# Input projection and depthwise convolution phase: half-length first convolutions, a new slot order at the end of each block pair, and a new schedule for loading and transposing the next block

A Trainium2 kernel in Tile, reviewed for correctness before it was run.

## The reference

~~~python
import jax, jax.numpy as jnp
from jax import lax
import numpy as np
D_MODEL = 1024
BATCH = 1
SEQ = 4096
DEPTH = 2
DEC_BATCH = 1
DEC_SEQ = 64
PAST_LEN = 256
CHUNK = 64
N_A = DEPTH // 2
N_B = DEPTH - N_A
D_CONV = D_MODEL
CONV_WIDTH = 31
N_HEADS = 16
N_KV_HEADS = 2
GROUP = N_HEADS // N_KV_HEADS
HEAD_DIM = 64
ATTN_DIM = N_HEADS * HEAD_DIM
KV_DIM = N_KV_HEADS * HEAD_DIM
WINDOW = 128
WINDOW_CHUNKS = WINDOW // CHUNK
EPS = 1e-6
NEG_INF = -1e30
kernel_name = 'streaming_conformer_swa_sink_yoco'
def rmsnorm(x, g):
    xf = x.astype(jnp.float32)
    y = xf * lax.rsqrt(jnp.mean(xf * xf, axis=-1, keepdims=True) + EPS)
    return (y * g.astype(jnp.float32)).astype(x.dtype)
def layernorm(x, g, b):
    xf = x.astype(jnp.float32)
    mu = jnp.mean(xf, axis=-1, keepdims=True)
    xc = xf - mu
    y = xc * lax.rsqrt(jnp.mean(xc * xc, axis=-1, keepdims=True) + EPS)
    return (y * g.astype(jnp.float32) + b.astype(jnp.float32)).astype(x.dtype)
def alibi_slopes():
    h = jnp.arange(1, N_HEADS + 1, dtype=jnp.float32)
    return (2.0 ** (-8.0 * h / N_HEADS)).reshape(N_KV_HEADS, GROUP)
def conformer_conv_layer(x, hist, pre_g, w_in, b_in, w_dw, b_dw, ln_g, ln_b, w_out, b_out, post_g):
    h = rmsnorm(x, pre_g)
    z = h @ w_in + b_in
    a, gl, gate = jnp.split(z, 3, axis=-1)
    u = a * jax.nn.sigmoid(gl)
    u_hist = jnp.concatenate([hist, u], axis=1)
    c = lax.conv_general_dilated(u_hist, w_dw[:, None, :], (1,), 'VALID',
                                 dimension_numbers=('NWC', 'WIO', 'NWC'),
                                 feature_group_count=D_CONV) + b_dw
    c = jax.nn.silu(layernorm(c, ln_g, ln_b)) * jax.nn.silu(gate)
    y = c @ w_out + b_out
    return x + rmsnorm(y, post_g), u_hist[:, -(CONV_WIDTH - 1):]
def sink_alibi_attention(q, k, v, q_pos, k_pos, sinks):
    s = jnp.einsum('bnqkgd,bnskd->bnkgqs', q.astype(jnp.float32) * (HEAD_DIM ** -0.5),
                   k.astype(jnp.float32))
    qp = q_pos[:, :, None]
    kp = k_pos[:, None, :]
    dist = jnp.abs(qp - kp).astype(jnp.float32)
    dchunk = qp // CHUNK - kp // CHUNK
    valid = (kp >= 0) & (dchunk >= 0) & (dchunk <= WINDOW_CHUNKS)
    s = s - alibi_slopes()[None, None, :, :, None, None] * dist[None, :, None, None]
    s = jnp.where(valid[None, :, None, None], s, NEG_INF)
    sink = sinks.astype(jnp.float32).reshape(N_KV_HEADS, GROUP)[None, None, :, :, None, None]
    m = jnp.maximum(jnp.max(s, axis=-1, keepdims=True), sink)
    p = jnp.exp(s - m)
    denom = jnp.sum(p, axis=-1, keepdims=True) + jnp.exp(sink - m)
    o = jnp.einsum('bnkgqs,bnskd->bnqkgd', p / denom, v.astype(jnp.float32))
    return o.astype(q.dtype)
def banded_context(k, v):
    B, T = k.shape[:2]
    nc = T // CHUNK
    pad = WINDOW_CHUNKS * CHUNK
    kp = jnp.pad(k, ((0, 0), (pad, 0), (0, 0), (0, 0))).reshape(B, nc + WINDOW_CHUNKS, CHUNK, N_KV_HEADS, HEAD_DIM)
    vp = jnp.pad(v, ((0, 0), (pad, 0), (0, 0), (0, 0))).reshape(B, nc + WINDOW_CHUNKS, CHUNK, N_KV_HEADS, HEAD_DIM)
    kb = jnp.concatenate([kp[:, j:j + nc] for j in range(WINDOW_CHUNKS + 1)], axis=2)
    vb = jnp.concatenate([vp[:, j:j + nc] for j in range(WINDOW_CHUNKS + 1)], axis=2)
    q_pos = jnp.arange(T, dtype=jnp.int32).reshape(nc, CHUNK)
    k_pos = ((jnp.arange(nc, dtype=jnp.int32)[:, None] - WINDOW_CHUNKS) * CHUNK
             + jnp.arange((WINDOW_CHUNKS + 1) * CHUNK, dtype=jnp.int32)[None, :])
    return kb, vb, q_pos, k_pos
def sample_context(k_all, v_all, n_new):
    L = k_all.shape[1]
    q_pos = (PAST_LEN + jnp.arange(n_new, dtype=jnp.int32))[None, :]
    k_pos = (PAST_LEN + n_new - L + jnp.arange(L, dtype=jnp.int32))[None, :]
    return k_all[:, None], v_all[:, None], q_pos, k_pos
def swa_layer(x, ctx, pre_g, w_in, sinks, w_out, post_g):
    kb, vb, q_pos, k_pos = ctx
    B, T = x.shape[:2]
    h = rmsnorm(x, pre_g)
    z = h @ w_in
    q, gate = jnp.split(z, 2, axis=-1)
    q = q.reshape(B, q_pos.shape[0], q_pos.shape[1], N_KV_HEADS, GROUP, HEAD_DIM)
    o = sink_alibi_attention(q, kb, vb, q_pos, k_pos, sinks).reshape(B, T, ATTN_DIM)
    y = (o * jax.nn.silu(gate)) @ w_out
    return x + rmsnorm(y, post_g)
def setup_inputs(seed: int = 0) -> dict:
    key = jax.random.key(seed)
    ks = jax.random.split(key, 24)
    f32 = jnp.float32
    def nrm(k, shape, scale):
        return jax.random.normal(k, shape, f32) * scale
    rows = min(WINDOW, PAST_LEN)
    return {
        'x_prompt': nrm(ks[0], (BATCH, SEQ, D_MODEL), 1.0),
        'x_sample': nrm(ks[1], (DEC_BATCH, DEC_SEQ, D_MODEL), 1.0),
        'state_conv': nrm(ks[2], (N_A, DEC_BATCH, CONV_WIDTH - 1, D_CONV), 0.5),
        'cache_k': nrm(ks[3], (DEC_BATCH, rows, N_KV_HEADS, HEAD_DIM), 1.0),
        'cache_v': nrm(ks[4], (DEC_BATCH, rows, N_KV_HEADS, HEAD_DIM), 1.0),
        'a_pre_g': 1.0 + nrm(ks[5], (N_A, D_MODEL), 0.05),
        'a_w_in': nrm(ks[6], (N_A, D_MODEL, 3 * D_CONV), D_MODEL ** -0.5),
        'a_b_in': nrm(ks[7], (N_A, 3 * D_CONV), 0.02),
        'a_w_dw': nrm(ks[8], (N_A, CONV_WIDTH, D_CONV), CONV_WIDTH ** -0.5),
        'a_b_dw': nrm(ks[9], (N_A, D_CONV), 0.02),
        'a_ln_g': 1.0 + nrm(ks[10], (N_A, D_CONV), 0.05),
        'a_ln_b': nrm(ks[11], (N_A, D_CONV), 0.02),
        'a_w_out': nrm(ks[12], (N_A, D_CONV, D_MODEL), D_CONV ** -0.5),
        'a_b_out': nrm(ks[13], (N_A, D_MODEL), 0.02),
        'a_post_g': 1.0 + nrm(ks[14], (N_A, D_MODEL), 0.05),
        'kv_g': 1.0 + nrm(ks[15], (D_MODEL,), 0.05),
        'w_kv': nrm(ks[16], (D_MODEL, 2 * KV_DIM), D_MODEL ** -0.5),
        'b_pre_g': 1.0 + nrm(ks[17], (N_B, D_MODEL), 0.05),
        'b_w_in': nrm(ks[18], (N_B, D_MODEL, 2 * ATTN_DIM), D_MODEL ** -0.5),
        'b_sinks': nrm(ks[19], (N_B, N_HEADS), 0.5),
        'b_w_out': nrm(ks[20], (N_B, ATTN_DIM, D_MODEL), ATTN_DIM ** -0.5),
        'b_post_g': 1.0 + nrm(ks[21], (N_B, D_MODEL), 0.05),
    }
def reference(x_prompt, x_sample, state_conv, cache_k, cache_v,
              a_pre_g, a_w_in, a_b_in, a_w_dw, a_b_dw, a_ln_g, a_ln_b, a_w_out, a_b_out, a_post_g,
              kv_g, w_kv, b_pre_g, b_w_in, b_sinks, b_w_out, b_post_g):
    def trunk(x, conv_hist, k_prefix, v_prefix):
        B, T = x.shape[:2]
        new_hist = []
        ctx = None
        k_all = None
        v_all = None
        for layer in range(DEPTH):
            if layer < N_A:
                i = layer
                x, h = conformer_conv_layer(x, conv_hist[i], a_pre_g[i], a_w_in[i], a_b_in[i],
                                            a_w_dw[i], a_b_dw[i], a_ln_g[i], a_ln_b[i],
                                            a_w_out[i], a_b_out[i], a_post_g[i])
                new_hist.append(h)
                if layer == N_A - 1:
                    kv = rmsnorm(x, kv_g) @ w_kv
                    k = kv[..., :KV_DIM].reshape(B, T, N_KV_HEADS, HEAD_DIM)
                    v = kv[..., KV_DIM:].reshape(B, T, N_KV_HEADS, HEAD_DIM)
                    if k_prefix is None:
                        k_all, v_all = k, v
                        ctx = banded_context(k, v)
                    else:
                        k_all = jnp.concatenate([k_prefix.astype(k.dtype), k], axis=1)
                        v_all = jnp.concatenate([v_prefix.astype(v.dtype), v], axis=1)
                        ctx = sample_context(k_all, v_all, T)
            else:
                j = layer - N_A
                x = swa_layer(x, ctx, b_pre_g[j], b_w_in[j], b_sinks[j], b_w_out[j], b_post_g[j])
        return x, jnp.stack(new_hist, axis=0), k_all[:, -WINDOW:], v_all[:, -WINDOW:]
    zero_hist = jnp.zeros((N_A, x_prompt.shape[0], CONV_WIDTH - 1, D_CONV), x_prompt.dtype)
    y_prompt, conv_p, k_p, v_p = trunk(x_prompt, zero_hist, None, None)
    y_sample, conv_s, k_s, v_s = trunk(x_sample, state_conv.astype(x_sample.dtype), cache_k, cache_v)
    return (y_prompt, y_sample, conv_p, conv_s, k_p, v_p, k_s, v_s)
_drawn_inputs = setup_inputs
def setup_inputs(seed=0):
    import zlib
    import numpy as np
    out = dict(_drawn_inputs(seed))
    spreads = {}
    factors = {'a_ln_b': 2.735, 'b_sinks': 3.232}
    for name, (base, spread) in spreads.items():
        noise = np.random.default_rng([zlib.crc32(name.encode()), seed]).standard_normal(out[name].shape)
        drawn = base * np.exp(spread * noise) if base else spread * noise
        out[name] = __import__('jax').numpy.asarray(drawn.astype(out[name].dtype))
    for name, factor in factors.items():
        out[name] = (out[name] * factor).astype(out[name].dtype)
    return out
~~~

## The kernel before

This version passed the check below.

Parts that the change does not touch are left out, as marked.

~~~python
from collections import deque
from contextlib import ExitStack
import numpy as np
import concourse.bass as bass
import concourse.tile as tile
from concourse import mybir
from concourse.masks import make_identity
from concourse._compat import with_exitstack
F16 = mybir.dt.float16
F32 = mybir.dt.float32
AF = mybir.ActivationFunctionType
ALU = mybir.AluOpType
PSUM = bass.MemoryType.PSUM
DRAM = bass.MemoryType.DRAM
P = 128
D = 1024
KB = D // P
G4 = P // 4
GF = D // 4
W31 = 31
HALO = W31 - 1
CH = 64
NH = 16
HD = 64
WIN = 128
EPS = 1e-6
SX = 16.0
SW = 64.0
SP = SX * SW
SQ = 4.0
SN = 512.0
TA = 512
TB = 256
KH = KB // 2
HN = 512
NSLOT = 13
POOL_TAPS = 11
SPLIT_FIRST = ("ps_gl_0_0", "ps_a_0_0", "ps_gl_1_0", "ps_a_1_0")
END_F = 0.7
SAMP_AT = 2
TC = 2 * TA
EARLY = 10
Y_SB = 10
LA_LAST = {36: -6, 39: -5, 43: -4}
LA_TAIL = ((), (-3,), (), (-2,), (), (-1,), (), ())
OA_TAIL = (1, 1, 1, 1, 1, 1, 1, 1)
LA_ORDER = (
    ("load", 6), ("loadg", 2), ("var", 3), ("sum1", 5), ("gate", 1), ("low", 1), ("center", 4), ("yadd", -1),
    ("silu", 2), ("sum2", 4), ("half0", 0), ("bcast", 3), ("yout", -1), ("mean", 5), ("half1", 0),
)
EARLY_D = 5.0
TAIL_D = 0.5
TAIL_P = 5.2
EARLY_P = 10.0
PER = 9.7
SHARE = (0.2, 0.1, 0.2, 0.1, 0.2, 0.2)
G_AT = 2
R_DW, R_DWB, R_LG, R_LB, R_BIN, R_HIST = 0, 31, 32, 33, 34, 37
NROW = R_HIST + HALO
# ... lines 60 to 65 left out
):
# ... lines 67 to 71 left out
    SEQ = x_p.shape[0]
    NS = x_s.shape[0]
    NT = SEQ + NS
    cpool = ctx.enter_context(tc.tile_pool(name="const", bufs=1))
    wpool = ctx.enter_context(tc.tile_pool(name="weights", bufs=1))
    dpool = ctx.enter_context(tc.tile_pool(name="scratch", bufs=1, space=DRAM))
    pst = ctx.enter_context(tc.tile_pool(name="ps", bufs=2, space=PSUM))
    def ps_mm(shape, name):
        return pst.tile(shape, F32, tag="mm", name=name, bufs=3)
    pcv, pacc = {}, {}
    def ps_cv(shape, name):
        return pcv["pool"].tile(shape, F32, tag="cv", name=name)
    def ps_s2(shape, name):
        return pst.tile(shape, F32, tag="s2", name=name, bufs=1)
    def blocks(sizes):
        out = []
        t = 0
        for n in sizes:
            out.append((t, n, x_p, y_p, t, False))
            t += n
        assert t == SEQ
        return out, (SEQ, NS, x_s, y_s, 0, True)
    ident = cpool.tile([P, P], F32, name="ident")
    make_identity(nc, ident)
    neghalf = cpool.tile([P, 1], F32, name="neghalf")
    nc.gpsimd.memset(neghalf, -0.5)
    gsc = cpool.tile([P, 3, KB], F32, name="gsc")
    fold = cpool.tile([P, P], F32, name="fold")
    c_scr = dpool.tile([KB, P, NT], F32, name="c_scr")
    g_scr = dpool.tile([KB, P, NT], F32, name="g_scr")
    u_scr = dpool.tile([KB, P, HALO + CH], F32, name="u_scr")
    x1_scr = dpool.tile([NT, D], F32, name="x1_scr")
    def slot(shape, dt, name):
        return wpool.tile(shape, dt, tag="w", name=name, bufs=NSLOT)
# ... lines 106 to 117 left out
    w_gt = Weight("w_gt")
    def split_weight(dst, src, st, kbs, c0, cn, dc0, gain, pool_hi=False, now=True, quads=False):
        if quads:
            src_v = src.rearrange("(g kb c) n -> g c kb n", g=4, c=G4)
# ... lines 122 to 128 left out
        def split():
            for i, kb in enumerate(kbs):
                hi = dst.at(0, kb, dc0, cn)
                lo = dst.at(1, kb, dc0, cn)
                sc = SW if gain is None else gsc[:, gain, kb : kb + 1]
                if pool_hi and i % 2:
                    nc.gpsimd.tensor_scalar(hi, st[:, i, :], scalar1=sc, scalar2=None, op0=ALU.mult)
                else:
# ... lines 137 to 143 left out
    def rstd_of(pool, ssq, np_, mul, add, name):
        r = pool.tile([P, 1], F32, tag="rr", name=name, bufs=6)
# ... lines 146 to 149 left out
        return r
    def mm3(out, wts, mov, low_last=False):
        n = len(wts)
        if low_last:
            for i in range(n):
                nc.tensor.matmul(out, wts[i][0], mov[i][0], start=i == 0, stop=False)
                nc.tensor.matmul(out, wts[i][0], mov[i][1], start=False, stop=False)
            for i in range(n):
                nc.tensor.matmul(out, wts[i][1], mov[i][0], start=False, stop=i == n - 1)
            return
        for i in range(n):
            wh, wl = wts[i]
            mh, ml = mov[i]
            nc.tensor.matmul(out, wh, mh, start=i == 0, stop=False)
            nc.tensor.matmul(out, wh, ml, start=False, stop=False)
            nc.tensor.matmul(out, wl, mh, start=False, stop=i == n - 1)
    def mm3_pair(out0, out1, wts, mov0, mov1):
        n = len(wts)
        for i in range(n):
            for wi, mi in ((0, 0), (0, 1), (1, 0)):
                for out, mov in ((out0, mov0), (out1, mov1)):
                    nc.tensor.matmul(
                        out, wts[i][wi], mov[i][mi], start=i == 0 and wi + mi == 0, stop=i == n - 1 and wi == 1
                    )
    def transpose_x(xh, n, hi, lo, half, name):
        ps = pst.tile([P, 4, P], F32, tag="tr", name=f"pst_{name}_{half}")
# ... lines 176 to 181 left out
    wk = ctx.enter_context(tc.tile_pool(name="wk", bufs=1))
    tn = ctx.enter_context(tc.tile_pool(name="tiny", bufs=1))
    sm = main_w.enter_context(tc.tile_pool(name="sm", bufs=2))
    ones = sm.tile([P, P], F32, tag="ones", name="ones", bufs=1)
    nc.gpsimd.memset(ones, 1.0 / D)
    pt = sm.tile([P, KB, NROW], F32, tag="pt", name="pt", bufs=1)
    wdw = pt[:, :, R_DW : R_DW + W31]
    def big(shape, dt, name):
        return wk.tile(shape, dt, tag="big", name=name, bufs=6)
    def quad(shape, dt, name):
        return wk.tile(shape, dt, tag="quad", name=name, bufs=8)
    ltiles = [(i * P, P, x_p, i * P) for i in range(SEQ // P)]
    ltiles.append((SEQ, NS, x_s, 0))
    def column_sum(src, n, name):
        s4 = sm.tile([P, 4, P], F32, tag="s4", name=f"s4_{name}", bufs=2)
# ... lines 197 to 200 left out
    L = [dict(t=t) for t in ltiles]
# ... lines 202 to 212 left out
    def ln_mean(ti):
        n = L[ti]["t"][1]
        L[ti]["mu"] = mu = pst.tile([P, 512], F32, tag="tr", name=f"mu_{ti}")
        nc.tensor.matmul(mu[:, :n], ones, L[ti]["s1"], start=True, stop=True)
    def ln_center(ti):
        n = L[ti]["t"][1]
# ... lines 219 to 230 left out
    def ln_var(ti):
        n = L[ti]["t"][1]
        var = L[ti]["mu"][:, 256:257]
        nc.tensor.matmul(var[:n], L[ti]["s2"], ones[:, 0:1], start=True, stop=True)
        r = sm.tile([P, 1], F32, tag="lnr", name=f"lnr_{ti}")
        nc.vector.tensor_scalar(r[:n], var[:n], scalar1=EPS, scalar2=None, op0=ALU.add)
        nc.gpsimd.tensor_tensor(out=r[:n], in0=r[:n], in1=neghalf[:n], op=ALU.pow)
        L[ti]["dg"] = dg = sm.tile([P, P], F32, tag="dg", name=f"dg_{ti}")
# ... lines 239 to 241 left out
    def ln_bcast(ti):
        n = L[ti]["t"][1]
        L[ti]["rb"] = rb = ps_s2([P, 512], f"rb_{ti}")
        nc.tensor.matmul(rb[:, :n], ones[:n, :], L[ti]["dg"][:n, :n], start=True, stop=True)
    def ln_silu(ti):
        n = L[ti]["t"][1]
# ... lines 248 to 252 left out
        for kb in range(KB):
            nc.scalar.activation(
                c[:, kb, :n], c[:, kb, :n], AF.Silu,
                scale=pt[:, kb, R_LG : R_LG + 1], bias=pt[:, kb, R_LB : R_LB + 1],
            )
    def ln_gate(ti):
# ... lines 259 to 270 left out
    def la_iter(ti, fns):
        def go(name, k):
            if name in fns and 0 <= k < len(L):
                fns[name](k)
        for name, ahead in LA_ORDER:
# ... lines 276 to 282 left out
    def pl_tile(tag, name):
        if rowv["early"] is None:
            return rowv["pool"].tile([P, D], F32, tag=tag, name=name)
# ... lines 286 to 294 left out
    def out_half(h):
        def run(ti):
# ... lines 297 to 304 left out
            if n < P:
# ... lines 306 to 310 left out
                return
            ps = (ps_cv if h and pcv else ps_mm)([P, 512], f"psy_{ti}_{h}")
            mm3(ps, wts, mov(h), True)
            L[ti]["ps"] = L[ti]["dst"] = L[ti].get("ps", ()) + (ps,)
        return run
    def y_add(ti):
        n = L[ti]["t"][1]
        dst = L[ti]["dst"]
        ssq = tn.tile([P, 2], F32, tag="ssqy", name=f"sy_{ti}", bufs=4)
# ... lines 320 to 341 left out
    def y_add_sb(ti):
# ... lines 343 to 348 left out
        ssq = tn.tile([P, 1], F32, tag="ssqy", name=f"sy_{ti}", bufs=4)
# ... lines 350 to 366 left out
    with ExitStack() as ph:
        pa = ph.enter_context(tc.tile_pool(name="pa", bufs=2, reuse_waits="tile"))
        pac = pacc["pool"] = ph.enter_context(tc.tile_pool(name="pac", bufs=1, space=PSUM))
        ba = pa.tile([P, KB], F32, tag="ba", name="ba", bufs=1)
        halo_p = pa.tile([P, KB, HALO], F32, tag="halo_p", name="halo_p", bufs=1)
        halo_s = pt[:, :, R_HIST : R_HIST + HALO]
        sizes = [TA] * (SEQ // TA)
        bl, sb = blocks(sizes)
        bl.append(sb)
        SB = len(bl) - 1
        def in_jobs(b):
            t0, T, xsrc, _, s0, samp = bl[b]
            hT = []
            def alloc():
                if samp:
                    hs = sm.tile([P, 4 * 4, NS], F16, tag="s4", name="hT_s", bufs=2)
                    hT.extend(hs[:, 4 * q : 4 * q + 4, :] for q in range(4))
                else:
                    hT.extend((big if b % 3 == 1 else quad)([P, 4, TA], F16, f"hT_{b}_{q}") for q in range(4))
            def mk(i):
                n = min(P, T - i * P)
                box = {}
                tk = slice(i * P, i * P + n)
                def load():
                    if b == 1:
                        tag = ("pacc", "pacc", "cout", "prod")[i]
                        box["x"] = pa.tile([P, TC], F32, tag=tag, name=f"x_{b}_{i}", bufs=1 + (i < 2))
# ... lines 394 to 396 left out
                def norm():
                    ssq = tn.tile([P, 1], F32, tag="ssqx", name=f"ssq_{b}_{i}", bufs=4)
                    junk = pa.tile([P, D], F16, tag="sig", name=f"junk_{b}_{i}")
# ... lines 400 to 413 left out
                return load, norm, (scale, tr(0), tr(1))
            loads, norms, trs = zip(*(mk(i) for i in range((T + P - 1) // P)))
            return hT, loads, norms, trs
        hT, loads, norms, trs = in_jobs(0)
# ... lines 418 to 420 left out
        ps = pst.tile([P, 4, P], F32, tag="tr", name="pst_apg")
# ... lines 422 to 425 left out
        def load_params():
# ... lines 427 to 435 left out
            for half in range(2):
                ps = pst.tile([P, 4, P], F32, tag="tr", name=f"pst_rows_{half}")
# ... lines 438 to 443 left out
            nc.vector.tensor_scalar_mul(ba, pt[:, :, R_BIN], SP)
            nc.vector.tensor_scalar_mul(wdw, wdw, 1.0 / SP)
            nc.vector.tensor_scalar_mul(halo_s, halo_s, SP)
        def load_gains():
# ... lines 448 to 450 left out
            nc.sync.dma_start(out=gr[:, G4:], in_=ins["b_pre_g"][0].rearrange("(q c) -> q c", c=G4))
            gt = rows[:, 2 * G4 : 4 * G4]
            nc.vector.transpose(gt, gr)
            gt = gt.rearrange("c (i g b) -> c i g b", i=2, g=4)
            for g in range(4):
                nc.vector.tensor_scalar_mul(gsc[g * G4 : g * G4 + G4, 1:3, :], gt[:, :, g, :], SW)
        a_w = ins["a_w_in"][0]
        def load_wa(dst, base, c0, cn):
            step = 1024 // cn
            for k0 in range(0, KB, step):
                st = big([P, step, cn], F32, "wst")
                split_weight(dst, a_w, st, list(range(k0, k0 + step)), base + c0, cn, c0, 0, True)
        def fetch_wa(dst, base, c0, cn):
            st = quad([P, KB, cn], F32, "wst")
            return split_weight(dst, a_w, st, list(range(KB)), base + c0, cn, c0, 0, True, False)
        def proj(hT, w, col, T, name):
            ps = ps_mm([P, TA], name)
            o = ps[:, :T]
            wts = [(w.at(0, kb, col, P), w.at(1, kb, col, P)) for kb in range(KB)]
# ... lines 470 to 475 left out
        def state_out(dst, halos):
            st = big([HALO, D], F32, "st_out")
            for half in range(2):
                ps = pst.tile([P, 4, P], F32, tag="tr", name=f"pst_st_{half}")
# ... lines 480 to 487 left out
            nc.sync.dma_start(out=dst, in_=st)
        dq, pq = deque(), deque()
        credit = {"d": 0.0, "p": 0.0}
        clock = {"slot": 0, "pacc": 0, "u": 0, "prod": 0}
        prods = slot([P, 2, TC], F32, "prods")
        LAG = 2
        def conv_jobs(b, j, u, T):
            t0 = bl[2 * b][0]
            cd = (T + 124) / 960.0
            cp = (2.5 * T + 190) / 1200.0
            box = {}
            def prod(k):
                def run():
                    if k == 0:
                        while clock["pacc"] >= 2:
                            force()
                        clock["pacc"] += 1
                        box["pacc"] = pa.tile([P, TC], F32, tag="pacc", name=f"pacc_{b}_{j}")
                    if k == 0:
                        dst = box["pacc"]
                    else:
                        clock["prod"] += 1
                        z = clock["prod"] % 3
                        dst = prods[:, z] if z < 2 else pa.tile([P, TC], F32, tag="prod", name=f"pr_{b}_{j}_{k}", bufs=1)
                    nc.scalar.activation(
                        dst[:, :T],
                        u[:, k : k + T],
                        AF.Identity,
                        scale=wdw[:, j, k : k + 1],
                        bias=pt[:, j, R_DWB : R_DWB + 1] if k == 0 else 0.0,
                    )
                    pacc = box["pacc"]
                    if k > 0:
                        nc.gpsimd.tensor_tensor(out=pacc[:, :T], in0=pacc[:, :T], in1=dst[:, :T], op=ALU.add)
                    if k == POOL_TAPS - 1:
                        box["ready"] = clock["slot"] + LAG
                return run
            def seed():
                box["acc"] = pac.tile([P, TC], F32, tag="acc", name=f"acc_{b}_{j}")
                k = POOL_TAPS
                nc.scalar.activation(
                    box["acc"][:, :T], u[:, k : k + T], AF.Identity, scale=wdw[:, j, k : k + 1], bias=0.0
                )
            def tap(k):
                def run():
                    acc = box["acc"]
                    nc.vector.scalar_tensor_tensor(
                        out=acc[:, :T], in0=u[:, k : k + T], scalar=wdw[:, j, k : k + 1], in1=acc[:, :T],
                        op0=ALU.mult, op1=ALU.add,
                    )
                return run
            def join():
                clock["pacc"] -= 1
                clock["u"] -= 1
                out = pa.tile([P, TC], F32, tag="cout", name=f"c_{b}_{j}", bufs=1)
                nc.vector.tensor_tensor(out=out[:, :T], in0=box["acc"][:, :T], in1=box["pacc"][:, :T], op=ALU.add)
                nc.sync.dma_start(out=c_scr[j, :, t0 : t0 + T], in_=out[:, :T])
            for k in range(POOL_TAPS):
                pq.append((cp if k else 0.0, prod(k), None))
            dq.append((0.0, seed, None))
# ... lines 548 to 550 left out
        def conv_s_steps(half):
            box = {}
            ks = slice(4 * half, 4 * half + 4)
            def load():
                us = box["us"] = sm.tile([P, 4, HALO + CH], F32, tag="s4", name=f"us_{half}", bufs=2)
                nc.sync.dma_start(out=us, in_=u_scr[ks].rearrange("k p t -> p k t"))
                box["acc"] = ps_s2([P, 4, CH], f"acc_s{half}")
            def tap(k):
                def run():
                    pr = sm.tile([P, 4, CH], F32, tag="s4", name=f"prs_{half}_{k}", bufs=2)
                    nc.gpsimd.tensor_tensor(
                        out=pr, in0=box["us"][:, :, k : k + CH],
                        in1=wdw[:, ks, k : k + 1].to_broadcast([P, 4, CH]), op=ALU.mult,
                    )
                    acc = box["acc"]
                    last = k == W31 - 1
                    dst = pr if last else acc
                    src = acc if k else pt[:, ks, R_DWB : R_DWB + 1].to_broadcast([P, 4, CH])
                    nc.vector.tensor_tensor(out=dst, in0=src, in1=pr, op=ALU.add)
                    if last:
                        nc.sync.dma_start(out=c_scr[ks, :, SEQ : SEQ + CH].rearrange("k p t -> p k t"), in_=dst)
                return run
            return [load] + [tap(k) for k in range(W31)]
        def pump(q, key, amount):
            credit[key] += amount
            while q and credit[key] > 0:
                cost, run, box = q[0]
                if box is not None and box.get("ready", 1 << 30) > clock["slot"]:
                    break
                q.popleft()
# ... lines 581 to 583 left out
        def force():
            cost, run, box = dq[0]
            if box is not None and box.get("ready") is None:
                pq.popleft()[1]()
            else:
                dq.popleft()
                run()
        def gate_slot(b, hT, j):
            t0, T = bl[b][:2]
            ps = proj(hT, w_gt, j * P, T, f"ps_gt_{b}_{j}")
            sg = pa.tile([P, TA], F32, tag="sig", name=f"sg_{b}_{j}")
            nc.scalar.activation(
                sg[:, :T], ps, AF.Silu, scale=1.0 / SP, bias=pt[:, j, R_BIN + 2 : R_BIN + 3]
            )
            nc.sync.dma_start(out=g_scr[j, :, t0 : t0 + T], in_=sg[:, :T])
        hT1, loads1, norms1, trs1 = in_jobs(1)
        def prep(norm, steps):
            norm()
            for fn in steps:
                fn()
        loads[1]()
        gl0 = fetch_wa(w_gl, D, 0, 128)
# ... lines 606 to 624 left out
        for g in range(4):
            wjobs.setdefault(6 * g + 1, []).append(lambda g=g: load_wa(w_gt, 2 * D, 256 * g, 256))
            if g < 3:
                wjobs.setdefault(12 * g + 7, []).append(lambda g=g: load_wa(w_gl, D, 256 * (g + 1), 256))
                wjobs.setdefault(12 * g + 8, []).append(lambda g=g: load_wa(w_a, 0, 256 * (g + 1), 256))
        def order(p):
            out = []
            if not p:
                out = [(k, 0, j) for j in range(2) for k in ("gl", "a")] + [("gt", 0, j) for j in range(2)]
                out += [(k, 1, j) for j in range(2) for k in ("gl", "a")] + [("gt", 0, j) for j in range(2, 4)]
            for j in range(0 if p else 2, KB):
                A, B = [("gl", 0, j), ("a", 0, j)], [("gl", 1, j), ("a", 1, j)]
                h = j // 4
                gts = [("gt", h, 2 * (j % 4) + z) for z in range(2)]
                out += A + gts + B if p and not h else A + B + gts
            return out
        SLOT = 24 * 0.2158
        tail = []
        sjobs = deque()
        def glu_slot(b, hT, j):
            t0, T, _, _, _, samp = bl[b]
            halo = halo_s if samp else halo_p
            ps = proj(hT, w_a, j * P, T, f"ps_a_{b}_{j}")
            o = HALO
            if samp:
                u = tn.tile([P, HALO + CH], F32, tag="us", name=f"us_{j}")
            elif b % 2 == 0:
                while clock["u"] >= 4:
                    force()
                clock["u"] += 1
                u = ubox[j] = pa.tile([P, HALO + TC], F32, tag="u", name=f"u_{b}_{j}", bufs=4)
            else:
                u = ubox[j]
                o += TA
            if o == HALO:
                nc.scalar.copy(u[:, :HALO], halo[:, j, :])
# ... lines 661 to 667 left out
            )
            if samp:
                nc.scalar.copy(halo[:, j, :], u[:, CH:])
                nc.sync.dma_start(out=u_scr[j], in_=u)
            elif b % 2:
                nc.scalar.copy(halo[:, j, :], u[:, TC:])
                conv_jobs(b // 2, j, u, TC)
        def sig_slot(b, hT, j):
            T = bl[b][1]
            ps = proj(hT, w_gl, j * P, T, f"ps_gl_{b}_{j}")
            sig = sigs[b] = pa.tile([P, TA], F32, tag="sig", name=f"sig_{b}_{j}")
            nc.scalar.activation(
                sig[:, :T], ps, AF.Sigmoid, scale=1.0 / SP, bias=pt[:, j, R_BIN + 1 : R_BIN + 2]
            )
        sigs, ubox = {}, {}
        NP = SB // 2
        sets = {0: hT, 1: hT1}
        late_prep = []
        for p in range(NP):
            sched = {}
            if late_prep:
                for z, fn in zip((0, 0, 0, 1, 1, 1), late_prep):
                    sched.setdefault(z, []).append(fn)
                late_prep = []
            if p + 1 < NP:
                a_, b_ = in_jobs(2 * p + 2), in_jobs(2 * p + 3)
                sets[2 * p + 2], sets[2 * p + 3] = a_[0], b_[0]
                for i in range(4):
                    for z, fn in zip((10, 13, 15, 16, 16), (a_[1][i], a_[2][i]) + a_[3][i]):
                        sched.setdefault(z + 6 * i, []).append(fn)
                for z, i in ((39, 0), (41, 1)):
                    sched.setdefault(z, []).append(b_[1][i])
                for i in range(2):
                    for fn in (b_[2][i],) + b_[3][i]:
                        sched.setdefault(44 + i, []).append(fn)
                    sched.setdefault(45 + i, []).append(b_[1][2 + i])
                for fn in (b_[2][2],) + b_[3][2]:
                    sched.setdefault(47, []).append(fn)
                late_prep = [b_[2][3], *b_[3][3]]
            if p == 0:
                hTs, l, nm, tr = in_jobs(SB)
                for z, fn in zip((36, 37, 38, 38, 38), (l[0], nm[0]) + tr[0]):
                    sched.setdefault(z, []).append(fn)
            if p == 1:
                load_gains()
            for m, (kind, half, j) in enumerate(order(p)):
                b = 2 * p + half
                both = b == SAMP_AT
                if p == 0:
                    for fn in wjobs.get(m, []):
                        fn()
                late = kind == "gt" and b == SB - 1
                if late:
                    tail.append((b, sets[b], j))
                elif kind == "gl":
                    sig_slot(b, sets[b], j)
                elif kind == "a":
                    glu_slot(b, sets[b], j)
                    if both:
                        sig_slot(SB, hTs, j)
                        glu_slot(SB, hTs, j)
                else:
                    gate_slot(b, sets[b], j)
                    if both:
                        gate_slot(SB, hTs, j)
                for fn in sched.get(m, []):
                    fn()
                if p + 1 == NP and m in LA_LAST:
                    la_iter(LA_LAST[m], la_fns)
                if not late:
                    clock["slot"] += 1
                    pump(pq, "p", SLOT)
                    pump(dq, "d", SLOT - (0.8 if kind == "a" else 0.2))
                if sjobs and not late:
                    sjobs.popleft()()
            if p == SAMP_AT // 2:
# ... lines 744 to 756 left out
        rowv["early"] = ec
        for q_, args in enumerate(tail):
            for ti in LA_TAIL[q_] if q_ < len(LA_TAIL) else ():
                la_iter(ti, la_fns)
# ... lines 761 to 763 left out
            gate_slot(*args)
            clock["slot"] += 1
            pump(pq, "p", TAIL_P)
            pump(dq, "d", TAIL_D)
        while oaj:
            w_oa_job()
        for ti in range(EARLY):
            la_iter(ti, la_fns)
            clock["slot"] += 2
            pump(pq, "p", EARLY_P)
            pump(dq, "d", EARLY_D)
        pump(pq, "p", 1e9)
        clock["slot"] += LAG
        pump(dq, "d", 1e9)
    pcv["pool"] = ctx.enter_context(tc.tile_pool(name="pcv", bufs=2, space=PSUM))
# ... lines 779 to 781 left out
    h_scr = dpool.tile([nb, 4, P, KB * TB], F16, name="h_scr")
    q_scr = dpool.tile([nb, 2, 2, P, 2, 4, P], F16, name="q_scr")
    k_scr = dpool.tile([2, P, SEQ], F16, name="k_scr")
    v_scr = dpool.tile([SEQ, 2, P], F16, name="v_scr")
    wg_scr = dpool.tile([2, P, 2, KH, HN], F16, name="wg_scr")
    wob_scr = dpool.tile([4, P, 2, KH, HN], F16, name="wob_scr")
    k_scs = dpool.tile([2, P, WIN + CH], F16, name="k_scs")
    v_scs = dpool.tile([WIN + CH, 2, P], F16, name="v_scs")
# ... lines 790 to 796 left out
    gq = cpool.tile([P, 4, KB], F32, name="gq")
    for j in range(4):
        nc.gpsimd.tensor_scalar(gq[:, j], gsc[:, 2], scalar1=2.0**j, scalar2=None, op0=ALU.mult)
    OPS = ("A11", "S1", "S2", "A12", "S3", "A22", "S4")
# ... lines 801 to 806 left out
    def strassen_chunk(pool, dst, names, base, i, hc):
        HC = HN // 2
        box = {}
        def load():
            box["st"] = st = pool.tile([P, 2, 2, HC], F32, tag="st", name="wst", bufs=1)
# ... lines 812 to 818 left out
        def comp():
# ... lines 820 to 830 left out
            def comb(name, a, b, op):
                v[name] = pool.tile([P, HC], F32, tag="sw", name=f"sw_{name}", bufs=2)
                nc.gpsimd.tensor_tensor(out=v[name], in0=v[a], in1=v[b], op=op)
            def put(name):
                if name in names:
                    o = dst[name][:, :, i, hc * HC : hc * HC + HC]
                else:
                    o = pool.tile([P, 2, HC], F16, tag="wo", name=f"wo_{name}", bufs=1)
# ... lines 839 to 853 left out
        return load, comp
    def sprod(ps, w, rhs, first, last):
        for j in range(KH):
            for kb in range(KH):
                for wz, rz in ((0, 0), (0, 1), (1, 0)):
                    nc.tensor.matmul(
                        ps[:, j, :], w[:, wz, kb, j * P : j * P + P], rhs(rz, kb),
                        start=first and j + kb + wz + rz == 0,
                        stop=last and j == KH - 1 and kb == KH - 1 and wz == 1,
                        skip_group_check=True,
                    )
    def strassen(w, h, t, tmp, out, nm):
        def bl(kh, th):
            return lambda z, kb: h[z][:, KH * kh + kb, th * P : th * P + P]
        def tl(x):
            return lambda z, kb: t[z][:, x, kb, :]
        X = {}
# ... lines 871 to 873 left out
        def p1():
            X["X"] = ps_mm([P, KH, P], f"sx_{nm}")
            sprod(X["X"], w["A11"], bl(0, 0), True, False)
            cp("P1", X["X"])
        def p5():
            X["Z"] = ps_cz([P, KH, P], f"sz_{nm}")
            sprod(X["Z"], w["S1"], tl(0), True, False)
        def p6():
            sprod(X["X"], w["S2"], tl(1), False, False)
            cp("U2", X["X"])
        def p2():
            X["W"] = ps_mm([P, KH, P], f"sw_{nm}")
            sprod(X["W"], w["A12"], bl(1, 0), True, True)
            out(0, 0, X["W"], X["P1"])
        def p7():
            sprod(X["X"], w["S3"], tl(2), False, False)
            cp("U3", X["X"])
            out(1, 1, X["Z"], X["U3"])
        def p4():
            sprod(X["X"], w["A22"], tl(3), False, True)
            out(1, 0, X["X"], None)
        def p3():
            sprod(X["Z"], w["S4"], bl(1, 1), False, True)
            out(0, 1, X["Z"], X["U2"])
        return [p1, p5, p6, p2, p7, p4, p3]
# ... lines 899 to 910 left out
    def prep_x1(b, xs):
# ... lines 912 to 915 left out
        for i in range((T + P - 1) // P):
            n = min(P, T - i * P)
            box = xs[i]
            def norm(i=i, n=n, box=box):
                x, nj = box["x"], n // G4
                ssq = tn.tile([P, 4], F32, tag="ssqx4", name=f"ssqx_{b}_{i}")
# ... lines 922 to 926 left out
                tot = pst.tile([P, 4, P], F32, tag="tr", name=f"tot_{b}_{i}")
                nc.tensor.matmul(tot[:, 0, :nj], fold, ssq[:, :nj], start=True, stop=True)
                r = box["r"] = tn.tile([P, 4], F32, tag="rr4", name=f"rx_{b}_{i}")
                nc.vector.tensor_scalar(
# ... lines 931 to 935 left out
            def tr(half, i=i, n=n, box=box):
# ... lines 937 to 939 left out
                ps = pst.tile([P, 2, GF], F32, tag="tr", name=f"pst_b{b}_{i}_{half}")
# ... lines 941 to 1003 left out
    def samp_half(w, h, t, half, ps):
        for j in range(KH):
            cs = slice(j * P, j * P + P)
            n = 0
            for kh in range(2):
                op = w[(("A11", "A12"), ("S1", "A22"))[half][kh]]
                for kb in range(KH):
                    for wz, rz in ((0, 0), (0, 1), (1, 0)):
                        if half == 1 and kh == 1:
                            m = t[0][:, rz, kb, :CH]
                        else:
# ... lines 1015 to 1017 left out
    def proj_qkv(b, ht, pool):
# ... lines 1019 to 1021 left out
        def put_k(src, n, scale, dst, name):
            o = pool.tile([P, 2, TB], F16, tag="ko", name=name, bufs=1)
# ... lines 1024 to 1028 left out
        def put_v(src, n, scale, dst, name):
            o = pool.tile([P, 2, P], F16, tag="vo", name=name)
# ... lines 1031 to 1035 left out
        def k_job():
            if samp:
                ck = big([P, D], F32, "cache_k")
                nc.sync.dma_start(out=ck[:, :P], in_=ins["cache_k"][0].rearrange("t k d -> t (k d)"))
                psk = pst.tile([P, 4, P], F32, tag="tr", name="ps_ck")
# ... lines 1041 to 1049 left out
        def v_job(i):
            n = min(P, T - i * P)
            last = samp or t0 + i * P + n == SEQ
            ps = ps_cv([P, 2 * P], f"psv_{b}_{i}")
            wts = [(hT[0][:, kb, i * P : i * P + n], hT[1][:, kb, i * P : i * P + n]) for kb in range(KB)]
            lo = 0 if last else P
            mv = [(w_kv.at(0, kb, lo, 2 * P - lo), w_kv.at(1, kb, lo, 2 * P - lo)) for kb in range(KB)]
            mm3(ps[:n, lo : 2 * P], wts, mv)
            put_v(ps[:n, P:], n, SX / SP, v_scs[WIN:] if samp else v_scr[t0 + i * P : t0 + i * P + n], f"vo_{b}_{i}")
            if last:
                kv = big([P, D], F32, f"kvo_{b}")
                nc.scalar.activation(kv[:n, : 2 * P], ps[:n], AF.Copy, scale=1.0 / SP)
# ... lines 1062 to 1066 left out
        def put_q(kv, th, src):
            n = min(P, T)
            if kv not in zq:
                zq[kv] = [pool.tile([P, 2, 4, P], F16, tag="qo", name=f"q{z}_{b}_{kv}", bufs=4) for z in range(2)]
# ... lines 1071 to 1073 left out
            nc.vector.scalar_tensor_tensor(out=zl, in0=src, scalar=scale, in1=zh, op0=ALU.mult, op1=ALU.subtract)
            zq[kv, th] = True
            if samp:
                for z, t in enumerate((zh, zl)):
                    nc.sync.dma_start(out=q_scr[b, kv, z, :, 0, :, :n], in_=t)
            elif (kv, 1 - th) in zq:
                for z, t in enumerate(zq[kv]):
                    nc.sync.dma_start(
                        out=q_scr[b, kv, z].rearrange("p h j t -> p (h j t)"), in_=t.rearrange("p h j t -> p (h j t)")
# ... lines 1083 to 1098 left out
    with ExitStack() as ph:
        pl = ph.enter_context(tc.tile_pool(name="pl", bufs=2, reuse_waits="tile"))
        load_rows(
            pl.tile([P, D], F32, tag="bo", name="bo", bufs=1), pl.tile([P, D], F32, tag="pga", name="pga", bufs=1)
# ... lines 1103 to 1107 left out
        def kv_chunk(k0):
            box = {}
            def load():
                st = pl.tile([P, 4, 2 * P], F32, tag="st", name="wst", bufs=1)
                box["f"] = split_weight(
                    w_kv, ins["w_kv"], st, list(range(k0, k0 + 4)), 0, 256, 0, 1, now=False, quads=True
                )
            return load, lambda: box["f"]()
# ... lines 1116 to 1119 left out
        for ti in range(EARLY, len(L) + 1):
# ... lines 1121 to 1130 left out
            if wnext:
                with queued():
                    wnext.pop()()
            elif wjobs:
                load, comp = wjobs.popleft()
                load()
# ... lines 1137 to 1139 left out
    stp = ctx.enter_context(tc.tile_pool(name="stp", bufs=1))
    CT = {}
    HT = {}
# ... lines 1143 to 1187 left out
    def tmp(name, tag):
        return stp.tile([P, KH, P], F32, tag=tag, name=name)
    bias = stp.tile([P, 3 * CH], F32, tag="bias", name="bias", bufs=1)
    nc.sync.dma_start(out=bias, in_=ins["alibi"])
    sk = stp.tile([P, 2, 4], F32, tag="sk", name="sk", bufs=1)
# ... lines 1193 to 1195 left out
    nsk = stp.tile([P, 2, 4], F32, tag="nsk", name="nsk", bufs=1)
    unsc = stp.tile([P, 2, 4], F32, tag="unsc", name="unsc", bufs=1)
# ... lines 1198 to 1201 left out
    def load_v(key, src, n):
        v = vt[key] = stp.tile([P, 3, 2, P], F16, tag="v", name=f"v_{key}", bufs=4)
# ... lines 1204 to 1209 left out
    def load_att(b):
# ... lines 1211 to 1217 left out
        for kv in range(2):
            raw = stp.tile([P, 2, 2, 4, P], F16, tag="qraw", name=f"qraw_{b}_{kv}", bufs=1)
# ... lines 1220 to 1233 left out
        ks = stp.tile([P, 2, 2, P + TB], F16, tag="ks", name=f"ks_{b}", bufs=2)
# ... lines 1235 to 1250 left out
    with ExitStack() as ph:
        p3 = ph.enter_context(tc.tile_pool(name="p3", bufs=2, reuse_waits="tile"))
# ... lines 1253 to 1256 left out
        def put_w_ob(g, k):
            box = {}
            def load():
                box["st"] = st = p3.tile([P, HN], F32, tag="wos", name=f"wob_{g}_{k}", bufs=1)
                nc.sync.dma_start(out=st, in_=wob_v[:, k, g * HN : g * HN + HN])
            def comp():
                w = p3.tile([P, 2, HN], F16, tag="wow", name=f"wobs_{g}_{k}", bufs=1)
# ... lines 1264 to 1307 left out
    with ExitStack() as ph:
        pb = ph.enter_context(tc.tile_pool(name="pb", bufs=2, reuse_waits="tile"))
        U, OG = {}, {}
        pgb = pb.tile([P, D], F32, tag="pgb", name="pgb", bufs=1)
        nc.sync.dma_start(out=pgb, in_=ins["b_post_g"][0].partition_broadcast(P))
        nc.vector.tensor_scalar_mul(pgb, pgb, 1.0 / SP)
        def att_scores(b, i, kv):
# ... lines 1315 to 1321 left out
            pbuf = pb.tile([P, 4, 6 * CH], F32, tag="p", name=f"p_{nm}")
            mx = pb.tile([P, 2, 4], F32, tag="mx", name=f"mx_{nm}")
# ... lines 1324 to 1350 left out
            def stats():
                st = u["st"] = pb.tile([P, 5, 2, 4], F32, tag="st", name=f"st_{nm}")
# ... lines 1353 to 1372 left out
        def att_probs(b, i, kv):
# ... lines 1374 to 1394 left out
            for kind, c0, w, _ in kinds:
                ps = pst.tile([P, 4, P], F32, tag="tr", name=f"ptr_{nm}_{kind}")
                for t in range(4):
                    nc.tensor.transpose(ps[:w, t, :], pbuf[:, t, c0 : c0 + w], ident)
                pT = pb.tile([P, 2, 4, P], F16, tag="pT", name=f"pT_{nm}_{kind}", bufs=3)
# ... lines 1400 to 1447 left out
        def y_jobs(b, i):
# ... lines 1449 to 1451 left out
            def half(h):
                ogT = OG[b, i]
                if h == 0:
                    box["x"] = x = big([P, D], F32, f"x1r_{b}_{i}")
                    nc.sync.dma_start(out=x[:n], in_=x1_scr[t0 + i * P : t0 + i * P + n, :])
                    box["ssq"] = tn.tile([P, 2], F32, tag="ssqy", name=f"ssqy_{b}_{i}", bufs=4)
# ... lines 1458 to 1553 left out
_INS = [
# ... lines 1555 to 1558 left out
def kernel(**inputs):
# ... lines 1560 to 1571 left out
    for name in _INS:
        a = np.ascontiguousarray(inputs[name])
        arrays[f"in_{name}"] = a
        args[name] = nc.dram_tensor(f"in_{name}", a.shape, _mybir.dt.from_np(a.dtype), kind="ExternalInput").ap()
# ... lines 1576 to 1578 left out
    args["alibi"] = nc.dram_tensor("alibi", arrays["alibi"].shape, F32, kind="ExternalInput").ap()
    outs = [
        nc.dram_tensor(f"out_{i}", s, F32, kind="ExternalOutput").ap() for i, s in enumerate(shapes)
# ... lines 1582 to 1587 left out
~~~

## The change

The change aims to keep the engines busier through the conformer phase. For the first two channel blocks of the first pair, the convolution runs as two 512-column jobs, so the Scalar, Pool and Vector engines can begin before the second half of `u` exists. The last two channel blocks of every pair now finish all their first-half projections before the second-half ones, which frees the first block's `hT` sooner. The loads, norms and scalings of the block after next, and the transposes of its first two x tiles, are spread over earlier slots to use this.

~~~diff
--- before.py
+++ after.py
@@ -38,8 +38,9 @@
 SPLIT_FIRST = ("ps_gl_0_0", "ps_a_0_0", "ps_gl_1_0", "ps_a_1_0")
 END_F = 0.7
 SAMP_AT = 2
 TC = 2 * TA
+HALVES = 2
 EARLY = 10
 Y_SB = 10
 LA_LAST = {36: -6, 39: -5, 43: -4}
 LA_TAIL = ((), (-3,), (), (-2,), (), (-1,), (), ())
@@ -490,10 +491,10 @@
         credit = {"d": 0.0, "p": 0.0}
         clock = {"slot": 0, "pacc": 0, "u": 0, "prod": 0}
         prods = slot([P, 2, TC], F32, "prods")
         LAG = 2
-        def conv_jobs(b, j, u, T):
-            t0 = bl[2 * b][0]
+        def conv_jobs(b, j, u, o, T, last):
+            t0 = bl[2 * b][0] + o
             cd = (T + 124) / 960.0
             cp = (2.5 * T + 190) / 1200.0
             box = {}
             def prod(k):
@@ -510,9 +511,9 @@
                         z = clock["prod"] % 3
                         dst = prods[:, z] if z < 2 else pa.tile([P, TC], F32, tag="prod", name=f"pr_{b}_{j}_{k}", bufs=1)
                     nc.scalar.activation(
                         dst[:, :T],
-                        u[:, k : k + T],
+                        u[:, o + k : o + k + T],
                         AF.Identity,
                         scale=wdw[:, j, k : k + 1],
                         bias=pt[:, j, R_DWB : R_DWB + 1] if k == 0 else 0.0,
                     )
@@ -525,21 +526,21 @@
             def seed():
                 box["acc"] = pac.tile([P, TC], F32, tag="acc", name=f"acc_{b}_{j}")
                 k = POOL_TAPS
                 nc.scalar.activation(
-                    box["acc"][:, :T], u[:, k : k + T], AF.Identity, scale=wdw[:, j, k : k + 1], bias=0.0
+                    box["acc"][:, :T], u[:, o + k : o + k + T], AF.Identity, scale=wdw[:, j, k : k + 1], bias=0.0
                 )
             def tap(k):
                 def run():
                     acc = box["acc"]
                     nc.vector.scalar_tensor_tensor(
-                        out=acc[:, :T], in0=u[:, k : k + T], scalar=wdw[:, j, k : k + 1], in1=acc[:, :T],
+                        out=acc[:, :T], in0=u[:, o + k : o + k + T], scalar=wdw[:, j, k : k + 1], in1=acc[:, :T],
                         op0=ALU.mult, op1=ALU.add,
                     )
                 return run
             def join():
                 clock["pacc"] -= 1
-                clock["u"] -= 1
+                clock["u"] -= last
                 out = pa.tile([P, TC], F32, tag="cout", name=f"c_{b}_{j}", bufs=1)
                 nc.vector.tensor_tensor(out=out[:, :T], in0=box["acc"][:, :T], in1=box["pacc"][:, :T], op=ALU.add)
                 nc.sync.dma_start(out=c_scr[j, :, t0 : t0 + T], in_=out[:, :T])
             for k in range(POOL_TAPS):
@@ -631,13 +632,15 @@
             out = []
             if not p:
                 out = [(k, 0, j) for j in range(2) for k in ("gl", "a")] + [("gt", 0, j) for j in range(2)]
                 out += [(k, 1, j) for j in range(2) for k in ("gl", "a")] + [("gt", 0, j) for j in range(2, 4)]
-            for j in range(0 if p else 2, KB):
+            for j in range(0 if p else 2, KB - 2):
                 A, B = [("gl", 0, j), ("a", 0, j)], [("gl", 1, j), ("a", 1, j)]
                 h = j // 4
                 gts = [("gt", h, 2 * (j % 4) + z) for z in range(2)]
                 out += A + gts + B if p and not h else A + B + gts
+            out += [(k, 0, j) for j in range(KB - 2, KB) for k in ("gl", "a")] + [("gt", 1, j) for j in range(4, 6)]
+            out += [(k, 1, j) for j in range(KB - 2, KB) for k in ("gl", "a")] + [("gt", 1, j) for j in range(6, 8)]
             return out
         SLOT = 24 * 0.2158
         tail = []
         sjobs = deque()
@@ -670,9 +673,14 @@
                 nc.scalar.copy(halo[:, j, :], u[:, CH:])
                 nc.sync.dma_start(out=u_scr[j], in_=u)
             elif b % 2:
                 nc.scalar.copy(halo[:, j, :], u[:, TC:])
-                conv_jobs(b // 2, j, u, TC)
+                if b == 1 and j < HALVES:
+                    conv_jobs(0, j, u, TA, TA, True)
+                else:
+                    conv_jobs(b // 2, j, u, 0, TC, True)
+            elif b == 0 and j < HALVES:
+                conv_jobs(0, j, u, 0, TA, False)
         def sig_slot(b, hT, j):
             T = bl[b][1]
             ps = proj(hT, w_gl, j * P, T, f"ps_gl_{b}_{j}")
             sig = sigs[b] = pa.tile([P, TA], F32, tag="sig", name=f"sig_{b}_{j}")
@@ -685,26 +693,28 @@
         late_prep = []
         for p in range(NP):
             sched = {}
             if late_prep:
-                for z, fn in zip((0, 0, 0, 1, 1, 1), late_prep):
+                for z, fn in zip((0, 0, 1, 1), late_prep):
                     sched.setdefault(z, []).append(fn)
                 late_prep = []
             if p + 1 < NP:
                 a_, b_ = in_jobs(2 * p + 2), in_jobs(2 * p + 3)
                 sets[2 * p + 2], sets[2 * p + 3] = a_[0], b_[0]
                 for i in range(4):
                     for z, fn in zip((10, 13, 15, 16, 16), (a_[1][i], a_[2][i]) + a_[3][i]):
                         sched.setdefault(z + 6 * i, []).append(fn)
-                for z, i in ((39, 0), (41, 1)):
+                for i, z in enumerate((33, 35, 43, 45)):
                     sched.setdefault(z, []).append(b_[1][i])
-                for i in range(2):
-                    for fn in (b_[2][i],) + b_[3][i]:
-                        sched.setdefault(44 + i, []).append(fn)
-                    sched.setdefault(45 + i, []).append(b_[1][2 + i])
-                for fn in (b_[2][2],) + b_[3][2]:
-                    sched.setdefault(47, []).append(fn)
-                late_prep = [b_[2][3], *b_[3][3]]
+                for i, z in enumerate((36, 37, 45, 46)):
+                    sched.setdefault(z, []).append(b_[2][i])
+                for i, z in enumerate((40, 41, 46, 47)):
+                    for fn in b_[3][i][:1]:
+                        sched.setdefault(z, []).append(fn)
+                for i, z in enumerate((42, 43)):
+                    for fn in b_[3][i][1:]:
+                        sched.setdefault(z, []).append(fn)
+                late_prep = [*b_[3][2][1:], *b_[3][3][1:]]
             if p == 0:
                 hTs, l, nm, tr = in_jobs(SB)
                 for z, fn in zip((36, 37, 38, 38, 38), (l[0], nm[0]) + tr[0]):
                     sched.setdefault(z, []).append(fn)
~~~

## The check

The check is the build for the chip, then a run in the instruction-level simulator with its race detector on. The run must end, and the outputs must be finite and agree with the reference within bounds. The ways it can end:

A. it passes
B. a data race: two accesses to the same memory (SBUF, PSUM or DRAM) that nothing orders, a PSUM bank conflict among them
C. a semaphore race: a wait that different increments can meet, or an increment or clear that is not ordered with a wait and can change what the wait sees
D. deadlock or hang: instructions wait on each other for ever, whether the build finds the cycle, the simulator stops, or the run times out
E. NaN or inf turns up in an output or on the way
F. wrong values: finite, but they differ from the reference by more than the check allows
G. a read of memory that was never written or still holds another tile's data, or an access out of bounds
H. the build refuses the kernel: no space, an operand or instruction that the hardware rules do not allow, or a check of the builder such as low-precision accumulation
I. the chip stops the program with an error

## The review, before the run

**Slot order.** `order(p)` still yields 48 entries. The loop covers gt(1,0..3) for j=4,5, and the new lines add gt(1,4..7) and both halves of j=6,7. In each tail group `gl` is directly followed by its `a`, so `sigs[b]`, keyed by block alone, is consumed before it is replaced. The weights for j=6,7 load at m=31 and 32 and are first used at m=36 and 37. Safe.

**Half convolutions.** With o=0 and T=512, the taps read at most `u[:, 0:542]`, which is halo plus first half and is already written. With o=512 they end at 1054 = HALO+TC. `t0` moves by `o`, so the two `c_scr` stores are disjoint. `clock["u"] -= last` releases `u` once, after the second job. `pacc` rises and falls once per job. At a_0_7 (m=39) the jobs of j=0..5 have joined, so `clock["u"]` is below 4 and `force()` is not called, although j=6 is not queued. Repeated tile names already occur (`"wst"`). Safe.

**`hT` reuse.** Block 2p+3 takes the slots of block 2p, whose last projection is now m=39. The transposes come at m=42 and 43 and at m=0 and 1 of the next pair, before half 1 starts at m=4. `late_prep` has four entries for the four positions. Safe.

**The `big` tag, pair 0.** This deserves the least trust. `big` has `bufs=6`. `hT_1` uses `big` (`b % 3 == 1`) and holds four slots until gt_1_7 at m=47, which leaves two. The x loads for b≠1 are in omitted lines. `quad` is full with `hT_0` and `hT_2`, and the weight slots are full, so those tiles very likely sit in `big`. Both schedules keep about two alive at once, which fits.

- x_3_0 is loaded at m=33 and x_3_1 at m=35. Their transposes are at m=42 and 43, and they hold both free slots until then, assuming `scale` works in place.
- The unchanged sample schedule `(36, 37, 38, 38, 38)` loads x_8_0 at m=36, norms it at 37 and transposes it at 38.

Previously x_3_0 came at m=39, after the sample tile was finished. Now three tiles need two slots. x_8_0 waits for x_3_0's transposes at m=42. Those write PSUM tiles of tag `tr`, which must be first written after the sample's `tr` tiles of m=38, and those need x_8_0. That is a cycle.

Reordering other ready work does not break it. `junk_8_0` is tag `sig` and precedes `sig_0_7` of m=38. Without that sigmoid, gl_0_7 and then the three-slot `mm` tag stall. So gt_1_7 never frees `hT_1`.

**End of pair 1.** `hT_4` holds four `big` slots, and x_5_2 and x_5_3 now both wait for the next pair's `late_prep`. Before, only x_5_3 did. If the omitted `if p == SAMP_AT // 2` block calls `state_out` directly, `st_out` finds no slot. Its two `tr` tiles would then block the transposes that free one.

**Other pairs.** In pair 2, `hT_7` takes the slots `hT_4` frees after m=39. x_7_2 and x_7_3 follow x_7_0 and x_7_1. No conflict.

**Early convolution against block 1's x tiles.** These share `pacc`, `cout` and `prod`. Block 1's preparation does not depend on convolution results, so a wait there should resolve.

**Races and numerics.** All tiles are tracked, and the arithmetic per output is unchanged. No new uninitialised read appears. SBUF and PSUM sizes are the same.

The remaining doubt is the omitted code: x_8_0 could live elsewhere, or `scale` could write to another tile and free x earlier.

A 0.18, B 0.02, C 0.01, D 0.70, E 0.01, F 0.03, G 0.02, H 0.02, I 0.01

Forecast: D

## The result

The version deadlocked.

~~~text
DeadlockException: Deadlock detected!
Tile us_1_3157 (needed by I-3158, InstTensorCopy from kernel.py::663) is waiting for a slot of tag 'us' of pool 'tiny' (bufs=1); all of that tag's slots are held by us_0_2810.
Tile early_0_8914 (needed by I-8918, InstDMACopy from kernel.py::291) is waiting for a slot of tag 'w' of pool 'weights' (bufs=13); all of that tag's slots are held by prods_126, w_a_00_79, w_a_01_80, w_a_10_81, w_a_11_82, w_gl_00_83, w_gl_01_84, w_gl_10_85, w_gl_11_86, w_gt_00_87, w_gt_01_88, w_gt_10_89, w_gt_11_90.
Tile x_8_0_2215 (needed by I-2216, InstDMACopy from kernel.py::397) is waiting for a slot of tag 'big' of pool 'wk' (bufs=6); all of that tag's slots are held by hT_1_0_330, hT_1_1_331, hT_1_2_332, hT_1_3_333, x_3_0_2068, x_3_1_2169.
Tile ps_gt_1_5_2367 (needed by I-2368, InstMatmult from kernel.py::164) is waiting for a slot of tag 'mm' of pool 'ps' (bufs=3); all of that tag's slots are held by ps_a_0_7_2310, ps_gl_0_7_2264, ps_gt_1_4_2338.
Tile u_2_2_3433 (needed by I-3434, InstTensorCopy from kernel.py::663) is waiting for a slot of tag 'u' of pool 'pa' (bufs=4); all of that tag's slots are held by u_0_6_2249, u_0_7_2335, u_2_0_2755, u_2_1_3102.
If the tiles on a line above must be live at the same time, raise bufs= for their tag or give some of them another tag.
  line 1593, in kernel: with _tile.TileContext(nc, schedule_with_timeline_sim=True) as tc:
~~~

## The repair

A later version passed the same check. Against the failing version:

~~~diff
--- before.py
+++ after.py
@@ -710,22 +710,24 @@
                 for i, z in enumerate((40, 41, 46, 47)):
                     for fn in b_[3][i][:1]:
                         sched.setdefault(z, []).append(fn)
                 for i, z in enumerate((42, 43)):
                     for fn in b_[3][i][1:]:
                         sched.setdefault(z, []).append(fn)
                 late_prep = [*b_[3][2][1:], *b_[3][3][1:]]
             if p == 0:
                 hTs, l, nm, tr = in_jobs(SB)
-                for z, fn in zip((36, 37, 38, 38, 38), (l[0], nm[0]) + tr[0]):
+                for z, fn in zip((29, 30, 32, 32, 32), (l[0], nm[0]) + tr[0]):
                     sched.setdefault(z, []).append(fn)
             if p == 1:
                 load_gains()
+            if p == SAMP_AT // 2 + 1:
+                sched.setdefault(3, []).append(lambda: state_out(cv_s[0, 0], halo_s))
             for m, (kind, half, j) in enumerate(order(p)):
                 b = 2 * p + half
                 both = b == SAMP_AT
                 if p == 0:
                     for fn in wjobs.get(m, []):
                         fn()
                 late = kind == "gt" and b == SB - 1
                 if late:
                     tail.append((b, sets[b], j))
@@ -745,19 +747,18 @@
                 if p + 1 == NP and m in LA_LAST:
                     la_iter(LA_LAST[m], la_fns)
                 if not late:
                     clock["slot"] += 1
                     pump(pq, "p", SLOT)
                     pump(dq, "d", SLOT - (0.8 if kind == "a" else 0.2))
                 if sjobs and not late:
                     sjobs.popleft()()
             if p == SAMP_AT // 2:
-                state_out(cv_s[0, 0], halo_s)
                 sjobs.extend(conv_s_steps(0) + conv_s_steps(1))
         state_out(cv_p[0, 0], halo_p)
         while sjobs:
             sjobs.popleft()()
         w_oa = Weight("w_oa")
         oaj = deque((c0, k0) for c0 in (0, 512) for k0 in range(0, KB, 2))
         def w_oa_job():
             c0, k0 = oaj.popleft()
             st = big([P, 2, 512], F32, "wst")
~~~

## Which parts matter

Each of these was run through the same check:

- only the part of the repair at lines 719 to 719 (from `for z, fn in zip((36, 37, 38, 38, 38), (l[0], nm[0]) + tr[0]):`) of the failing version: deadlocked ("DeadlockException: Deadlock detected! / Tile early_0_8914 (needed by I-8918, InstDMACopy from kernel.py::291) is waiting for a slot of tag 'w' of pool 'weights' (bufs=13); all of that tag's slots are held by prods_126, w_a_00_79, w_a_01_80, w_a_10_81, w_a_11_82, w_gl_00_83, w_gl_01_84, w_gl_10_85, w_gl_11_86, w_gt_00_87, w_gt_01_88, w_gt_10_89, w_gt_11_90. / Tile st_out_5260 (needed by I-5266, InstActivation from kernel.py::483) is waiting for a slot of tag 'big' of pool 'wk' (bufs=6); all of that tag's slots are held by hT_4_0_3656, hT_4_1_3657, hT_4_2_")
- only the part of the repair at lines 723 to 723 (from `for m, (kind, half, j) in enumerate(order(p)):`) of the failing version: deadlocked, as before
- only the part of the repair at lines 754 to 754 (from `state_out(cv_s[0, 0], halo_s)`) of the failing version: deadlocked, as before
- the repair without its part at lines 719 to 719 (from `for z, fn in zip((36, 37, 38, 38, 38), (l[0], nm[0]) + tr[0]):`) of the failing version: deadlocked, as before
- the repair without its part at lines 723 to 723 (from `for m, (kind, half, j) in enumerate(order(p)):`) of the failing version: produced NaN or inf ("output 0 (1, 4096, 1024): relative error 1.549e-06 (under 2e-2 is asked for); farthest at (0, 1887, 877): 2.167113780975342 for 2.1671321392059326 / output 1 (1, 64, 1024): relative error 1.543e-06 (under 2e-2 is asked for); farthest at (0, 37, 478): -0.9321744441986084 for -0.9321615695953369 / output 2 (1, 1, 30, 1024): relative error 5.905e-07 (under 2e-2 is asked for); farthest at (0, 0, 8, 140): 2.9063875675201416 for 2.9063844680786133")
- the repair without its part at lines 754 to 754 (from `state_out(cv_s[0, 0], halo_s)`) of the failing version: deadlocked ("DeadlockException: Deadlock detected! / Tile early_0_8928 (needed by I-8932, InstDMACopy from kernel.py::291) is waiting for a slot of tag 'w' of pool 'weights' (bufs=13); all of that tag's slots are held by prods_126, w_a_00_79, w_a_01_80, w_a_10_81, w_a_11_82, w_gl_00_83, w_gl_01_84, w_gl_10_85, w_gl_11_86, w_gt_00_87, w_gt_01_88, w_gt_10_89, w_gt_11_90. / Tile st_out_5260 (needed by I-5266, InstActivation from kernel.py::483) is waiting for a slot of tag 'big' of pool 'wk' (bufs=6); all of that tag's slots are held by hT_4_0_3656, hT_4_1_3657, hT_4_2_")

## Why

**The fault is slot order in tag `big` (`bufs=6`), in two places.** The report shows only the first.

**First cycle, end of pair 0.** In the new `order(0)`, slots 36 to 41 are gl_0_6, a_0_6, gl_0_7, a_0_7, gt_1_4 and gt_1_5. `hT_1` is in `big` because `1 % 3 == 1`. Its last reader is gt_1_7 at m=47, so two slots are left.

`for i, z in enumerate((33, 35, 43, 45)):` loads x_3_0 at m=33 and x_3_1 at m=35. `enumerate((42, 43))` holds back their transposes to m=42 and 43. The sample schedule `(36, 37, 38, 38, 38)` stayed, so x_8_0 loads at m=36. In code order the holders x_3_0_2068 and x_3_1_2169 precede the waiter x_8_0_2215, which finds all six slots held. The report's `big` line says this.

The slots never come free:

- The x_3_0 transposes write `tr` tiles. The sample's `tr` tiles at m=38 come earlier in code order, must be first written earlier, and need x_8_0.
- `junk_8_0` (m=37) has tag `sig` and needs x_8_0, so `sig_0_7` (m=38) cannot be written before it. `ps_gl_0_7` is then not evacuated, nor is `ps_a_0_7`. `ps_gt_1_4` needs `sg_1_4`, a later `sig` tile. These are the three `mm` holders ahead of `ps_gt_1_5`, so gt_1_7 never runs and `hT_1` stays.

Before the change, x_8_0 was transposed at m=38 and x_3_0 loaded at m=39. The `us`, `u` and `early_0` lines are later work stalled behind this.

**Second cycle, end of pair 1.** `hT_4` holds four `big` slots. `late_prep = [*b_[3][2][1:], *b_[3][3][1:]]` now leaves both x_5_2 and x_5_3 untransposed until pair 2; formerly only x_5_3 was left. `state_out(cv_s[0, 0], halo_s)` then asks for `st_out`. Its two `tr` tiles can be filled, but the copies out wait for `st_out`. The late transposes come after them in code order and need those `tr` slots.

**The repair.**

- `(29, 30, 32, 32, 32)` finishes the sample tile before x_3_0 loads at m=33. Alone, it removes the first wait in tag `big` and uncovers `st_out_5260`; the `early_0` line stays in the report. Without it, the kernel deadlocks as before.
- Removing the call at line 754 clears the second cycle. With the rest of the repair in place but this call kept, `st_out` still deadlocks.
- Adding the call at m=3 of pair 2, after the late transposes at m=0 and 1, restores the output. Without it the kernel builds and runs but gives NaN or inf. The repair's other lines hold no call for `cv_s`, so an unwritten conv_s output explains this, although the shown text stops at output 2.

All three parts are needed, and they cure the cause by changing order. The `HALVES` convolutions and the new `order` remain in the passing version, so neither has to go.

**Not settled.** The second report is cut off before x_5_2 and x_5_3, so naming them rests on the code. The bodies of `norm`, `scale` and `tr` are left out. No run shows which x_3 wait binds first, or whether a larger `bufs` would fit.

## On a chip

Nothing reaches the chip: the exception comes from the scheduler at `with _tile.TileContext(nc, schedule_with_timeline_sim=True) as tc:`, while the kernel is built. The cycle runs over slots and the code order in which a tag's tiles must be first written, and the Trainium skill's "Debugging Trainium Hangs" names an unsatisfiable set of dependencies or waits as a cause of hangs, so the same waits in that same order on a chip would be expected to hang; no run shows that.

## The review in hindsight

The forecast was right, and so was the mechanism. The deciding step was to set the unchanged sample schedule beside the new loads: "Previously x_3_0 came at m=39, after the sample tile was finished. Now three tiles need two slots." The tool's `big` line lists exactly the six holders that the review counted. The step through `junk_8_0` and `sig_0_7` also predicted the stalled `mm` tag.

The review gave the second cycle as conditional, because the block was left out: "If the omitted `if p == SAMP_AT // 2` block calls `state_out` directly, `st_out` finds no slot." The repair's diff shows that it did call it directly, and the run with only line 719 deadlocked on `st_out`.

One sentence is loose: "Both schedules keep about two alive at once, which fits" leaves out the sample tile and is overturned by the lines after it.

## What to carry to other kernels

When loads are moved earlier or transposes later, recount the live tiles of the shared tag slot by slot, and include schedules that the change did not touch, such as a one-off job for another block. Check also whether the tile that must free a slot needs another tag whose earlier tiles, in code order, belong to the waiter. Look at work left over at a loop's end: one more tile carried into the next trip can starve a call placed between trips. After one deadlock is fixed, expect that another may have been hidden behind it.
